# A change to a kernel

A Trainium2 kernel in Tile. Each change is traced through the code before it is run; then its result is given, and at the end why.

## The inputs

From the reference program:

~~~python
D_MODEL = 1024
BATCH = 1
SEQ = 2048
DEPTH = 1
DEC_BATCH = 1
DEC_SEQ = 512
PAST_LEN = 128
GRID_W = 64
Q_BLOCK = 128
ROPE_THETA = 10000.0
EPS = 1e-6
A_HEADS = 8
A_KV_HEADS = 2
A_HEAD_DIM = 64
A_WIDTH = A_HEADS * A_HEAD_DIM
B_HEADS = 8
B_NOPE = 64
B_ROPE = 32
B_V = 64
B_Q_RANK = 384
B_KV_RANK = 256
B_WIDTH = B_HEADS * B_V
IN_SIZES = (A_HEADS * A_HEAD_DIM, A_KV_HEADS * A_HEAD_DIM, A_KV_HEADS * A_HEAD_DIM, A_WIDTH,
            B_Q_RANK, B_KV_RANK, B_ROPE, B_WIDTH, D_MODEL, D_MODEL)
IN_WIDTH = sum(IN_SIZES)
kernel_name = 'hybrid_gqa_mla_encoder'
_drawn_inputs = setup_inputs
def setup_inputs(seed: int = 0) -> dict:
    key = jax.random.key(seed)
    ks = jax.random.split(key, 20)
    f32 = jnp.float32
    def nrm(k, shape, s):
        return jax.random.normal(k, shape, f32) * s
    def gain(k, d):
        return 1.0 + 0.02 * jax.random.normal(k, (DEPTH, d), f32)
    return {
        'x_prompt': jax.random.normal(ks[0], (BATCH, SEQ, D_MODEL), f32),
        'x_sample': jax.random.normal(ks[1], (DEC_BATCH, DEC_SEQ, D_MODEL), f32),
        'c_prompt': jax.random.normal(ks[2], (BATCH, D_MODEL), f32),
        'c_sample': jax.random.normal(ks[3], (DEC_BATCH, D_MODEL), f32),
        'ada_w': nrm(ks[4], (DEPTH, D_MODEL, 3 * D_MODEL), 0.2 * D_MODEL ** -0.5),
        'ada_b': nrm(ks[5], (DEPTH, 3 * D_MODEL), 0.02),
        'pre_norm_g': gain(ks[6], D_MODEL),
        'post_norm_g': gain(ks[7], D_MODEL),
        'w_in': nrm(ks[8], (DEPTH, D_MODEL, IN_WIDTH), D_MODEL ** -0.5),
        'a_q_norm_g': gain(ks[9], A_HEAD_DIM),
        'a_k_norm_g': gain(ks[10], A_HEAD_DIM),
        'b_q_norm_g': gain(ks[11], B_Q_RANK),
        'b_q_up': nrm(ks[12], (DEPTH, B_Q_RANK, B_HEADS * (B_NOPE + B_ROPE)), B_Q_RANK ** -0.5),
        'b_kv_norm_g': gain(ks[13], B_KV_RANK),
        'b_kv_up': nrm(ks[14], (DEPTH, B_KV_RANK, B_HEADS * (B_NOPE + B_V)), B_KV_RANK ** -0.5),
        'a_out': nrm(ks[15], (DEPTH, A_WIDTH, D_MODEL), A_WIDTH ** -0.5),
        'b_out': nrm(ks[16], (DEPTH, B_WIDTH, D_MODEL), B_WIDTH ** -0.5),
        'w_o': nrm(ks[17], (DEPTH, D_MODEL, D_MODEL), D_MODEL ** -0.5),
    }
def setup_inputs(seed=0):
    import zlib
    import numpy as np
    out = dict(_drawn_inputs(seed))
    spreads = {}
    factors = {'pre_norm_g': 8.0,
     'post_norm_g': 8.0,
     'a_q_norm_g': 8.0,
     'a_k_norm_g': 8.0,
     'b_q_norm_g': 8.0,
     'b_kv_norm_g': 8.0}
    for name, (base, spread) in spreads.items():
        noise = np.random.default_rng([zlib.crc32(name.encode()), seed]).standard_normal(out[name].shape)
        drawn = base * np.exp(spread * noise) if base else spread * noise
        out[name] = jnp.asarray(drawn.astype(out[name].dtype))
    for name, factor in factors.items():
        out[name] = (out[name] * factor).astype(out[name].dtype)
    return out
~~~

## The kernel

This version passes the check below. Parts that the changes do not touch are left out, as marked.

~~~python
import numpy as np
import concourse.bass as bass
import concourse.tile as tile
from concourse import mybir
from concourse.masks import make_identity
F32 = mybir.dt.float32
F32R = mybir.dt.float32r
AF = mybir.ActivationFunctionType
ALU = mybir.AluOpType
AX = mybir.AxisListType
PSUM = bass.MemoryType.PSUM
DRAM = bass.MemoryType.DRAM
P = 128
D = 1024
KD = D // P
NP_TOK = 2048
NS_TOK = 512
NTOK = NP_TOK + NS_TOK
CH = 512
NCH = NTOK // CH
# ... lines 21 to 23 left out
C_AQ, C_AG, C_BQ, C_BKV, C_BG = 0, 768, 1280, 1664, 1952
def emit(tc, x_prompt, x_sample, c_prompt, c_sample, ada_w, ada_b, pre_g, post_g, w_in,
         aq_g, ak_g, bq_g, b_q_up, bkv_g, b_kv_up, a_out, b_out, w_o, tab_a, tab_b,
# ... lines 27 to 29 left out
    def nm(s):
        uid[0] += 1
        return f"{s}_{uid[0]}"
    def dma(out, in_):
        nc.sync.dma_start(out=out, in_=in_)
    def x_rows(t0, n):
        if t0 < NP_TOK:
            return x_prompt[0, t0:t0 + n, :]
        return x_sample[0, t0 - NP_TOK:t0 - NP_TOK + n, :]
    def y_rows(t0, n):
        if t0 < NP_TOK:
            return y_prompt[0, t0:t0 + n, :]
        return y_sample[0, t0 - NP_TOK:t0 - NP_TOK + n, :]
    def f32(ap):
        return ap.bitcast(F32)
    def split(src, h, l):
        nc.scalar.copy(out=h, in_=src)
        nc.vector.tensor_tensor(out=l, in0=src, in1=f32(h), op=ALU.subtract)
    def rstd(pool, ss, n, width):
        r = pool.tile([P, width], F32, tag="rs", name=nm("rs"), bufs=4)
        nc.gpsimd.tensor_scalar(out=r, in0=ss, scalar1=1.0 / n, scalar2=EPS, op0=ALU.mult, op1=ALU.add)
# ... lines 51 to 53 left out
    def rope(pool, ps3, cc, ss, H, d, r, out3):
        hf = d // 2
        t1 = pool.tile([P, H, d], F32, tag="rp1", name=nm("rp1"), bufs=2)
        t2 = pool.tile([P, H, d], F32, tag="rp2", name=nm("rp2"), bufs=2)
        def bc(a, w):
            return a.unsqueeze(1).to_broadcast([P, H, w])
        nc.vector.tensor_tensor(out=t1, in0=ps3, in1=bc(cc, d), op=ALU.mult)
        nc.vector.tensor_tensor(out=t2[:, :, 0:hf], in0=ps3[:, :, hf:d], in1=bc(ss[:, 0:hf], hf), op=ALU.mult)
        nc.vector.tensor_tensor(out=t2[:, :, hf:d], in0=ps3[:, :, 0:hf], in1=bc(ss[:, hf:d], hf), op=ALU.mult)
        if r is None:
            nc.vector.tensor_tensor(out=out3, in0=t1, in1=t2, op=ALU.add)
        else:
            nc.vector.tensor_tensor(out=t1, in0=t1, in1=t2, op=ALU.add)
            nc.vector.tensor_tensor(out=out3, in0=t1, in1=r.unsqueeze(2).to_broadcast([P, H, d]), op=ALU.mult)
    dram_cm = tc.tile_pool(name="dram", bufs=1, space=DRAM)
    const_cm = tc.tile_pool(name="const", bufs=1)
    with dram_cm as dram, const_cm as const:
        def dt(name, *shape):
            return dram.tile(list(shape), F32, name=name)
        aq_s = [dt(f"aq{s}", 4, P, NTOK) for s in "hl"]
        ak_s = [dt(f"ak{s}", P, NTOK) for s in "hl"]
        va_s = dt("va", NTOK, 2, P)
        lq_s = [dt(f"lq{s}", 3, P, NTOK) for s in "hl"]
        lk_s = [dt(f"lk{s}", 2, P, NTOK) for s in "hl"]
        kr_s = [dt(f"kr{s}", 32, NTOK) for s in "hl"]
        bqn_s = [dt(f"bqn{s}", 4, P, NTOK) for s in "hl"]
        bqr_s = [dt(f"bqr{s}", 256, NTOK) for s in "hl"]
        bkn_s = [dt(f"bkn{s}", 4, P, NTOK) for s in "hl"]
        vb_s = dt("vb", NTOK, 8, P)
# ... lines 83 to 89 stand in the diff
        ident = const.tile([P, P], F32, name="ident")
        make_identity(nc, ident)
        mhalf = const.tile([P, 8], F32, name="mhalf")
        nc.gpsimd.memset(mhalf, -0.5)
# ... lines 94 to 99 stand in the diff
    def __init__(self, d):
        self.__dict__.update(d)
def in_proj(tc, nc, env):
    e = NS(env)
    dma, nm, split, rope, f32 = e.dma, e.nm, e.split, e.rope, e.f32
    with tc.tile_pool(name="ip", bufs=1, side="left") as ip, \
            tc.tile_pool(name="ip_ps", bufs=1, space=PSUM) as pp:
        def mm_bank():
            return pp.tile([P, CH], F32, tag="mm", name=nm("mm"), bufs=5)
        def tr_bank():
            return pp.tile([P, CH], F32, tag="tr", name=nm("tr"), bufs=3)
        xt = {}
        def load_x(c):
            tiles = []
            for tt in range(4):
                t = ip.tile([P, D], F32, tag="x", name=nm("x"), bufs=7)
                dma(t, e.x_rows(c * CH + tt * P, P))
                tiles.append(t)
            xt[c] = tiles
        load_x(0)
        vec = ip.tile([56, P], F32, name="vec")
        dma(vec[0:8, :], e.c_prompt[0].rearrange("(k p) -> k p", p=P))
# ... lines 122 to 126 left out
        nc.tensor.transpose(out=vps[:, 0:56], in_=vec, identity=e.ident[0:56, 0:56])
# ... lines 128 to 131 left out
        nc.vector.tensor_scalar(out=cs, in0=cs, scalar1=1.0, scalar2=None, op0=ALU.add)
        nc.vector.reciprocal(out=cs, in_=cs)
        nc.vector.tensor_tensor(out=cs, in0=cs, in1=vecT[:, 0:16], op=ALU.mult)
        csv = cs.rearrange("p (g k) -> p k g", k=8)
        def ada_third(third):
            mps = mm_bank()
            for k in range(KD):
                w = ip.tile([P, 4, 384], F32, tag="wraw", name=nm("wada"), bufs=2)
                wv = w.rearrange("p a b -> p (a b)")[:, 0:D]
                dma(wv, e.ada_w[0, k * P:(k + 1) * P, third * D:(third + 1) * D])
# ... lines 142 to 148 left out
        m1 = ada_third(1)
        nc.vector.tensor_tensor(out=e.av, in0=m1, in1=bvec(40), op=ALU.add)
        nc.vector.tensor_scalar(out=e.av, in0=e.av, scalar1=1.0, scalar2=None, op0=ALU.add)
        nc.vector.tensor_tensor(out=e.av, in0=e.av, in1=bvec(16), op=ALU.mult)
        m0 = ada_third(0)
        nc.vector.tensor_tensor(out=e.bv, in0=m0, in1=bvec(32), op=ALU.add)
# ... lines 155 to 162 left out
        for c in range(4):
            ta = ip.tile([P, 4, P], F32, tag="ta", name=nm("ta"), bufs=1)
            dma(ta, e.tab_a[c * CH:(c + 1) * CH, :].rearrange("(t p) d -> p t d", p=P))
            tb = ip.tile([P, 4, 256], F32, tag="tab", name=nm("tb"), bufs=2)
            def gb(g, a, b):
                return g[:, a:b].unsqueeze(1).to_broadcast([P, 4, b - a])
            for i, g in enumerate((gq, gk)):
                o = 128 * i
                nc.vector.tensor_tensor(out=tb[:, :, o:o + 64], in0=ta[:, :, 0:64], in1=gb(g, 0, 64), op=ALU.mult)
                nc.vector.tensor_tensor(out=tb[:, :, o + 64:o + 96], in0=ta[:, :, 64:96], in1=gb(g, 32, 64), op=ALU.mult)
                nc.vector.tensor_tensor(out=tb[:, :, o + 96:o + 128], in0=ta[:, :, 96:128], in1=gb(g, 0, 32), op=ALU.mult)
            dma(e.tabs[c * CH:(c + 1) * CH, :].rearrange("(t p) d -> p t d", p=P), tb)
        hts = {}
        def prep(c):
# ... lines 177 to 180 left out
            for t in tiles:
                junk = ip.tile([P, D], F32, tag="junk", name=nm("junk"), bufs=1)
                ss = ip.tile([P, 1], F32, tag="ss1", name=nm("ss1"), bufs=4)
                nc.scalar.activation(out=junk, in_=t, func=AF.Square, accum_out=ss)
                r = e.rstd(ip, ss, D, 1)
                nc.vector.tensor_scalar(out=t, in0=t, scalar1=r, scalar2=None, op0=ALU.mult)
            hh = ip.tile([P, KD, CH], F32R, tag="hh", name=nm("hh"), bufs=2)
            hl = ip.tile([P, KD, CH], F32R, tag="hl", name=nm("hl"), bufs=2)
            for k in range(KD):
                ps = tr_bank()
                for tt in range(4):
                    nc.tensor.transpose(out=ps[:, tt * P:(tt + 1) * P], in_=tiles[tt][:, k * P:(k + 1) * P],
                                        identity=e.ident)
                nc.scalar.activation(out=ps, in_=ps, func=AF.Identity, scale=e.av[:, k, g:g + 1],
                                     bias=e.bv[:, k, g:g + 1])
                split(ps, hh[:, k, :], hl[:, k, :])
            hts[c] = (hh, hl)
        def load_w(c0, n):
            out = []
            for kh in range(2):
                raw = ip.tile([P, 4, 384], F32, tag="wraw", name=nm("wraw"), bufs=2)
# ... lines 202 to 208 left out
        def tm_mm(w, n, c, tt):
            ps = mm_bank()
            hh, hl = hts[c]
# ... lines 212 to 220 left out
        def heads_stat(ps, H):
# ... lines 222 to 224 left out
            nc.vector.tensor_reduce(out=ss[:, 0:H], in_=sq[:, 0:H * 64].rearrange("p (h d) -> p h d", d=64),
                                    axis=AX.X, op=ALU.add)
# ... lines 227 to 241 left out
        def proc_a1(w, c):
            tb = ip.tile([P, 4, 256], F32, tag="tab", name=nm("tab"), bufs=2)
# ... lines 244 to 253 left out
            for hp in range(3):
                to_fm(tiles, hp * P, P, [s[hp, :, c * CH:(c + 1) * CH] for s in e.aq_s])
        def proc_a2(w, c):
            tb = tab.pop(c)
            tiles = []
            for tt in range(4):
                ps = tm_mm(w, 384, c, tt)
                r = heads_stat(ps, 4)
                o = rot_tile()
                for i in range(2):
                    sl = slice(128 * i, 128 * i + 128)
                    rope(ip, ps[:, sl].rearrange("p (h d) -> p h d", d=64), tb[:, tt, 128 * i:128 * i + 64],
                         tb[:, tt, 128 * i + 64:128 * i + 128], 2, 64, r[:, 2 * i:2 * i + 2],
                         o[:, sl].rearrange("p (h d) -> p h d", d=64))
                v = ip.tile([P, 2, 2, 64], F32R, tag="va", name=nm("va"), bufs=2)
                split(ps[:, 256:384].rearrange("p (g d) -> p g d", d=64), v[:, :, 0, :], v[:, :, 1, :])
                t0 = c * CH + tt * P
                dma(e.va_s[t0:t0 + P], f32(v).rearrange("p g s d -> p g (s d)"))
                tiles.append(o)
            to_fm(tiles, 0, P, [s[3, :, c * CH:(c + 1) * CH] for s in e.aq_s])
            to_fm(tiles, P, P, [s[:, c * CH:(c + 1) * CH] for s in e.ak_s])
# ... lines 275 to 280 left out
        def proc_b1(w, c):
            tiles = []
            for tt in range(4):
                ps = tm_mm(w, 384, c, tt)
                o = rot_tile()
                lat_norm(ps, 384, gbq, o)
                tiles.append(o)
            for k in range(3):
                to_fm(tiles, k * P, P, [s[k, :, c * CH:(c + 1) * CH] for s in e.lq_s])
        def proc_b2(w, c):
            tb = ip.tile([P, 4, 64], F32, tag="tbb", name=nm("tbb"), bufs=2)
            dma(tb, e.tab_b[tok0(c):tok0(c) + CH, :].rearrange("(t p) d -> p t d", p=P))
            tiles = []
            for tt in range(4):
                ps = tm_mm(w, 288, c, tt)
                o = rot_tile()
                lat_norm(ps, 256, gbk, o[:, 0:256])
                rope(ip, ps[:, 256:288].rearrange("p (h d) -> p h d", d=32), tb[:, tt, 0:32], tb[:, tt, 32:64],
                     1, 32, None, o[:, 256:288].rearrange("p (h d) -> p h d", d=32))
                tiles.append(o)
            for k in range(2):
                to_fm(tiles, k * P, P, [s[k, :, c * CH:(c + 1) * CH] for s in e.lk_s])
            to_fm(tiles, 256, 32, [s[:, c * CH:(c + 1) * CH] for s in e.kr_s])
        def gate_group(c0, n):
            def proc(w, c):
                hh, hl = hts[c]
                for f in range(n // P):
# ... lines 308 to 310 left out
                    for k in range(KD):
                        wh, wl = (a[:, k % 4, f * P:(f + 1) * P] for a in w[k // 4])
                        for lt, rt in ((wh, hh), (wh, hl), (wl, hh)):
                            nc.tensor.matmul(ps, lhsT=lt, rhs=rt[:, k, :], start=(i == 0), stop=(i == 23))
# ... lines 315 to 317 left out
                    if col < C_BG:
                        dst = e.g_s[0][(col - C_AG) // P]
                    elif col < C_BG + 512:
                        dst = e.g_s[1][(col - C_BG) // P]
                    else:
                        j = (col - C_BG - 512) // P
                        dst = e.m_s[j // 8][j % 8]
                    if col < C_BG + 512:
                        nc.vector.tensor_tensor(out=g, in0=ps, in1=g, op=ALU.mult)
                    dma(dst[:, c * CH:(c + 1) * CH], g)
# ... lines 328 to 330 left out
        for i in range(7):
            n = 384 if i < 6 else 256
            groups.append((C_BG + 384 * i, n, gate_group(C_BG + 384 * i, n)))
        sets = [(0, 1), (2, 3), (4,)]
        for c in sets[0]:
            prep(c)
        for si, cset in enumerate(sets):
            for gi, (c0, n, proc) in enumerate(groups):
                w = load_w(c0, n)
                for ci, c in enumerate(cset):
                    proc(w, c)
                    if gi == len(groups) - 1 and si + 1 < len(sets) and ci < len(sets[si + 1]):
                        prep(sets[si + 1][ci])
            if si == 0:
                m2 = ada_third(2)
                gpf = ip.tile([P, 2, 8], F32, name="gpf")
                nc.vector.tensor_tensor(out=gpf.rearrange("p g f -> p f g"), in0=m2, in1=bvec(48), op=ALU.add)
                nc.vector.tensor_tensor(out=gpf, in0=gpf, in1=vecT[:, 24:32].unsqueeze(1).to_broadcast([P, 2, 8]),
                                        op=ALU.mult)
                gps = tr_bank()
                nc.tensor.transpose(out=gps[0:16, 0:P], in_=gpf.rearrange("p g f -> p (g f)"), identity=e.ident)
# ... lines 352 to 366 stand in the diff
        nc.vector.memset(f32(k3a), 0.0)
# ... lines 368 to 479 stand in the diff
                return kcur["v"]
# ... lines 481 to 525 stand in the diff
                for i in range(2):
                    dma(f32(j.q1[64 * i:64 * i + 64, :]), src[0])
                dma(f32(j.qz[0:64, :]), src[1])
                j.qm, j.km = j.q1, j.k1
                j.passes = lambda ks: ((j.k1[:, ks], j.q1), (j.k2[:, ks], j.qz))
                j.scale = SC_A
# ... lines 532 to 539 stand in the diff
                dma(f32(j.q2[0:64, :]), qn[1])
                for t in (j.qm, j.q2):
                    for i in range(2):
                        dma(f32(t[64 + 32 * i:96 + 32 * i, :]), qr[0])
                dma(f32(j.qz[0:32, :]), qr[1])
                j.km = j.k2
# ... lines 546 to 575 stand in the diff
                ks = slice(kt * P, (kt + 1) * P)
                st = pp.tile([P, CH], F32, tag="st", name=nm("st"), bufs=3)
                ps = j.passes(ks)
                for i, (a, b) in enumerate(ps):
                    nc.tensor.matmul(st, lhsT=a, rhs=b, start=(i == 0), stop=(i == len(ps) - 1))
                if kt % 2 == 0:
                    hs.append(at.tile([P, 2, CH], F32R, tag="ph", name=nm("ph"), bufs=3))
# ... lines 583 to 656 stand in the diff
    nc.scalar.copy(out=dst[0][:, k, :], in_=raw)
    nc.gpsimd.tensor_tensor(out=dst[1][:, k, :], in0=raw, in1=e.f32(dst[0][:, k, :]), op=ALU.subtract)
def tail(tc, nc, env, wt_):
# ... lines 660 to 668 stand in the diff
        gp = None
        for t0 in range(0, NTOK, T):
            sl = slice(t0, t0 + T)
            if t0 in (0, NP_TOK):
                gp = tl.tile([P, D], F32, tag="gp", name=nm("gp"), bufs=1)
                g = 0 if t0 == 0 else 1
                dma(gp, e.gp_s[8 * g:8 * g + 8, :].rearrange("f p -> (f p)").partition_broadcast(P))
            y = []
            for br in range(2):
                o = tl.tile([P, 4, T], F32, tag="o", name=nm("o"), bufs=2)
                gt = tl.tile([P, 4, T], F32, tag="g", name=nm("g"), bufs=1)
                dma(o, e.o_s[br][:, :, sl].rearrange("k p t -> p k t"))
                dma(gt, e.g_s[br][:, :, sl].rearrange("k p t -> p k t"))
                rt = tl.tile([P, 4, T], F32, tag="rt", name=nm("rt"), bufs=1)
                c, u0 = t0 // CH, t0 % CH
                rsv = e.rsum[br][c].rearrange("(k two) t -> two k t", two=2)
                for i in range(2):
                    dma(rt[64 * i:64 * i + 64], rsv[i, :, u0:u0 + T].partition_broadcast(64))
                nc.gpsimd.tensor_tensor(out=gt, in0=gt, in1=rt, op=ALU.mult)
                nc.gpsimd.tensor_tensor(out=o, in0=o, in1=gt, op=ALU.mult)
                h = tl.tile([P, 4, T], F32R, tag=f"yh{br}", name=nm("yh"), bufs=1)
                l = tl.tile([P, 4, T], F32R, tag=f"yl{br}", name=nm("yl"), bufs=1)
                split(o, h, l)
                y.append((h, l))
            mh = tl.tile([P, KD, T], F32R, tag="mh", name=nm("mh"), bufs=1)
            ml = tl.tile([P, KD, T], F32R, tag="ml", name=nm("ml"), bufs=1)
            for d in range(KD):
                mt = tl.tile([P, 2, T], F32, tag="mt", name=nm("mt"), bufs=3)
                for br in range(2):
                    dma(mt[:, br, :], e.m_s[br][d, :, sl])
                ps = pp.tile([P, 2, T], F32, tag="ab", name=nm("ab"), bufs=3)
                for br in range(2):
                    i = 0
                    for k in range(4):
                        wh, wl = (w[:, k, d * P:(d + 1) * P] for w in wab[br])
                        yh, yl = (a[:, k, :] for a in y[br])
                        for a, b in ((wh, yh), (wh, yl), (wl, yh)):
                            nc.tensor.matmul(ps[:, br, :], lhsT=a, rhs=b, start=(i == 0), stop=(i == 11))
                            i += 1
                nc.vector.tensor_tensor(out=mt, in0=ps, in1=mt, op=ALU.mult)
                nc.gpsimd.tensor_tensor(out=mt[:, 0, :], in0=mt[:, 0, :], in1=mt[:, 1, :], op=ALU.add)
                split(mt[:, 0, :], mh[:, d, :], ml[:, d, :])
            for tt in range(T // P):
                xt = tl.tile([P, D], F32, tag="x", name=nm("x"), bufs=2)
                dma(xt, e.x_rows(t0 + tt * P, P))
                ts = slice(tt * P, (tt + 1) * P)
                ss = tl.tile([P, 2], F32, tag="ss", name=nm("ss"), bufs=2)
                zs = []
                for hf in range(2):
                    fs = slice(hf * CH, (hf + 1) * CH)
                    z = pp.tile([P, CH], F32, tag="z", name=nm("z"), bufs=4)
                    i = 0
                    for k in range(KD):
                        for a, b in ((mh, wo[0]), (mh, wo[1]), (ml, wo[0])):
                            nc.tensor.matmul(z, lhsT=a[:, k, ts], rhs=b[:, k, fs], start=(i == 0), stop=(i == 23))
                            i += 1
                    junk = tl.tile([P, CH], F32, tag="t", name=nm("junk"), bufs=2)
                    nc.scalar.activation(out=junk, in_=z, func=AF.Square, accum_out=ss[:, hf:hf + 1])
                    zs.append(z)
                sm = tl.tile([P, 1], F32, tag="sm", name=nm("sm"), bufs=2)
                nc.gpsimd.tensor_tensor(out=sm, in0=ss[:, 0:1], in1=ss[:, 1:2], op=ALU.add)
                r = e.rstd(tl, sm, D, 1)
                for hf in range(2):
                    fs = slice(hf * CH, (hf + 1) * CH)
                    t = tl.tile([P, CH], F32, tag="t", name=nm("t"), bufs=2)
                    nc.vector.scalar_tensor_tensor(out=t, in0=zs[hf], scalar=r, in1=gp[:, fs], op0=ALU.mult, op1=ALU.mult)
                    nc.gpsimd.tensor_tensor(out=xt[:, fs], in0=xt[:, fs], in1=t, op=ALU.add)
                dma(e.y_rows(t0 + tt * P, P), xt)
    wt_cm.__exit__(None, None, None)
_INS = ['x_prompt', 'x_sample', 'c_prompt', 'c_sample', 'ada_w', 'ada_b', 'pre_norm_g', 'post_norm_g', 'w_in',
        'a_q_norm_g', 'a_k_norm_g', 'b_q_norm_g', 'b_q_up', 'b_kv_norm_g', 'b_kv_up', 'a_out', 'b_out', 'w_o']
_OUTS = [((1, NP_TOK, D), 'float32'), ((1, NS_TOK, D), 'float32')]
def rope_table(n, d):
# ... lines 742 to 747 left out
    ang = np.concatenate([row[:, None] * inv, col[:, None] * inv], axis=-1)
    c, s = np.cos(ang), np.sin(ang)
    return np.ascontiguousarray(np.concatenate([c, c, -s, s], axis=-1).astype(np.float32))
def kernel(**inputs):
# ... lines 752 to 755 left out
    for name in _INS:
        a = np.ascontiguousarray(inputs[name])
        arrays[f"in_{name}"] = a
        args.append(nc.dram_tensor(f"in_{name}", a.shape, mybir.dt.from_np(a.dtype), kind="ExternalInput").ap())
    for name, d in (("tab_a", 64), ("tab_b", 32)):
        a = rope_table(NP_TOK, d)
        arrays[name] = a
        args.append(nc.dram_tensor(name, a.shape, mybir.dt.from_np(a.dtype), kind="ExternalInput").ap())
    for i, (shape, dtype) in enumerate(_OUTS):
        args.append(nc.dram_tensor(f"out_{i}", shape, mybir.dt.from_np(np.dtype(dtype)), kind="ExternalOutput").ap())
# ... lines 766 to 769 left out
~~~

## The check

Each version is built for the chip and then run in the instruction-level simulator with its race detector on. The run must end, and the outputs must be finite and agree with the reference within bounds. A version can fail by a data race, a semaphore race, a deadlock, NaN or inf, wrong values, a read of memory that it has not written, or a refusal by the build. The simulator fills memory that was never written with NaN and refuses most reads of bytes that still belong to an earlier tile. Tile gives a tile its slot at its first write; tiles of one tag take their slots in the order in which the code first writes them, while other ready work may be reordered; a deadlock over slots is found when the kernel is built.

## Change 1, to the kernel above

~~~diff
--- before.py
+++ after.py
@@ -83,7 +83,7 @@
         g_s = [dt("ga", 4, P, NTOK), dt("gb", 4, P, NTOK)]
         m_s = [dt("ma", 8, P, NTOK), dt("mb", 8, P, NTOK)]
         o_s = [dt("oa", 4, P, NTOK), dt("ob", 4, P, NTOK)]
-        sums = [dt("sa", NCH, 8, CH), dt("sb", NCH, 8, CH)]
+        sums = [dt("sa", NCH, 2, 8, CH), dt("sb", NCH, 2, 8, CH)]
         rsum = [dt("ra", NCH, 8, CH), dt("rb", NCH, 8, CH)]
         tabs = dt("tabs", NP_TOK, 256)
         gp_s = dt("gps", 16, P)
@@ -94,6 +94,7 @@
         av = const.tile([P, 8, 2], F32, name="av")
         bv = const.tile([P, 8, 2], F32, name="bv")
         in_proj(tc, nc, locals())
+        up_proj(tc, nc, locals())
         wt = attention(tc, nc, locals())
         tail(tc, nc, locals(), wt)
 class NS:
@@ -352,15 +353,101 @@
                 gpr = ip.tile([16, P], F32, name="gpr")
                 nc.vector.tensor_copy(out=gpr, in_=gps[0:16, 0:P])
                 dma(e.gp_s, gpr)
+def up_proj(tc, nc, env):
+    e = NS(env)
+    dma, nm, split, rope, f32 = e.dma, e.nm, e.split, e.rope, e.f32
+    with tc.tile_pool(name="up", bufs=1, side="right", reuse_waits="tile") as up, \
+            tc.tile_pool(name="up_ps", bufs=1, space=PSUM, reuse_waits="tile") as pp:
+        def bank():
+            return pp.tile([P, CH], F32, tag="u", name=nm("u"), bufs=5)
+        wq_n = [up.tile([P, 3, CH], F32R, name=f"wqn{s}") for s in "hl"]
+        wq_r = [up.tile([P, 3, 256], F32R, name=f"wqr{s}") for s in "hl"]
+        wk_n = [up.tile([P, 2, CH], F32R, name=f"wkn{s}") for s in "hl"]
+        wk_v = [up.tile([P, 2, CH], F32R, name=f"wkv{s}") for s in "hl"]
+        for k in range(2):
+            raw = up.tile([P, 1024], F32, tag="uraw", name=nm("uraw"), bufs=1)
+            dma(raw, e.b_kv_up[0, k * P:(k + 1) * P, :])
+            rv = raw.rearrange("p (h e) -> p h e", e=128)
+            for dst, a, b in ((wk_n, 0, 64), (wk_v, 64, 128)):
+                d0, d1 = (t[:, k, :].rearrange("p (h d) -> p h d", h=8) for t in dst)
+                split(rv[:, :, a:b], d0, d1)
+        for k in range(3):
+            raw = up.tile([P, 1024], F32, tag="uraw", name=nm("uraw"), bufs=1)
+            dma(raw[:, 0:768], e.b_q_up[0, k * P:(k + 1) * P, :])
+            rv = raw[:, 0:768].rearrange("p (h e) -> p h e", e=96)
+            for dst, a, b in ((wq_n, 0, 64), (wq_r, 64, 96)):
+                d0, d1 = (t[:, k, :].rearrange("p (h d) -> p h d", h=8) for t in dst)
+                split(rv[:, :, a:b], d0, d1)
+        def mm3(ps, nk, st, mv):
+            i = 0
+            for k in range(nk):
+                for a, b in ((0, 0), (0, 1), (1, 0)):
+                    nc.tensor.matmul(ps, lhsT=st(a, k), rhs=mv(b, k), start=(i == 0), stop=(i == 3 * nk - 1))
+                    i += 1
+        def out_fm(ps, dst):
+            h = up.tile([P, CH], F32R, tag="uh", name=nm("uh"), bufs=2)
+            l = up.tile([P, CH], F32R, tag="ul", name=nm("ul"), bufs=2)
+            split(ps, h, l)
+            dma(dst[0], f32(h))
+            dma(dst[1], f32(l))
+        for c in range(NCH):
+            sl = slice(c * CH, (c + 1) * CH)
+            lq = [up.tile([P, 3, CH], F32R, tag=f"lq{s}", name=nm("lq"), bufs=1) for s in "hl"]
+            lk = [up.tile([P, 2, CH], F32R, tag=f"lk{s}", name=nm("lk"), bufs=1) for s in "hl"]
+            for s in range(2):
+                dma(f32(lk[s]), e.lk_s[s][:, :, sl].rearrange("k p t -> p k t"))
+                dma(f32(lq[s]), e.lq_s[s][:, :, sl].rearrange("k p t -> p k t"))
+            tb = up.tile([P, 4, 64], F32, tag="utb", name=nm("utb"), bufs=1)
+            t0 = (c % 4) * CH
+            dma(tb, e.tab_b[t0:t0 + CH, :].rearrange("(t p) d -> p t d", p=P))
+            for hp in range(4):
+                fs = slice(hp * P, (hp + 1) * P)
+                ps = bank()
+                mm3(ps, 2, lambda a, k: wk_n[a][:, k, fs], lambda b, k: lk[b][:, k, :])
+                out_fm(ps, [s[hp, :, sl] for s in e.bkn_s])
+            for tt in range(4):
+                ts = slice(tt * P, (tt + 1) * P)
+                ps = bank()
+                mm3(ps, 2, lambda a, k: lk[a][:, k, ts], lambda b, k: wk_v[b][:, k, :])
+                v = up.tile([P, 8, 2, 64], F32R, tag="uv", name=nm("uv"), bufs=2)
+                split(ps.rearrange("p (h d) -> p h d", d=64), v[:, :, 0, :], v[:, :, 1, :])
+                a = c * CH + tt * P
+                dma(e.vb_s[a:a + P], f32(v).rearrange("p h s d -> p h (s d)"))
+            for hp in range(4):
+                fs = slice(hp * P, (hp + 1) * P)
+                ps = bank()
+                mm3(ps, 3, lambda a, k: wq_n[a][:, k, fs], lambda b, k: lq[b][:, k, :])
+                out_fm(ps, [s[hp, :, sl] for s in e.bqn_s])
+            rts = []
+            for tt in range(4):
+                ts = slice(tt * P, (tt + 1) * P)
+                ps = bank()
+                mm3(ps[:, 0:256], 3, lambda a, k: lq[a][:, k, ts], lambda b, k: wq_r[b][:, k, :])
+                rt = up.tile([P, 256], F32, tag="urt", name=nm("urt"), bufs=4)
+                rope(up, ps[:, 0:256].rearrange("p (h d) -> p h d", d=32), tb[:, tt, 0:32], tb[:, tt, 32:64],
+                     8, 32, None, rt.rearrange("p (h d) -> p h d", d=32))
+                rts.append(rt)
+            for q in range(2):
+                ps = bank()
+                for tt in range(4):
+                    nc.tensor.transpose(out=ps[:, tt * P:(tt + 1) * P], in_=rts[tt][:, q * P:(q + 1) * P],
+                                        identity=e.ident)
+                out_fm(ps, [s[q * P:(q + 1) * P, sl] for s in e.bqr_s])
+class Job:
+    pass
+LEAD = 4
 def attention(tc, nc, env):
     e = NS(env)
-    dma, nm, split, rope, f32 = e.dma, e.nm, e.split, e.rope, e.f32
-    up_cm = tc.tile_pool(name="up", bufs=1, side="right", reuse_waits="tile")
-    up = up_cm.__enter__()
+    dma, nm, f32 = e.dma, e.nm, e.f32
     with tc.tile_pool(name="at", bufs=1, side="left", reuse_waits="tile") as at, \
             tc.tile_pool(name="at_ps", bufs=1, space=PSUM, reuse_waits="tile") as pp:
-        def misc():
-            return pp.tile([P, CH], F32, tag="misc", name=nm("misc"), bufs=1)
+        def pv_bank():
+            return pp.tile([P, CH], F32, tag="pv", name=nm("pv"), bufs=3)
+        def mp_bank():
+            return pp.tile([P, CH], F32, tag="mp", name=nm("mp"), bufs=2)
+        wt_cm = tc.tile_pool(name="wt", bufs=1, side="right", reuse_waits="tile")
+        wt = wt_cm.__enter__()
+        wa = load_ab(nc, e, wt, wt, e.a_out, "wa")
         onesr = at.tile([P, 64], F32R, name="onesr")
         nc.vector.memset(f32(onesr), 1.0)
         k3a = at.tile([P, NTOK], F32R, name="k3a")
@@ -368,112 +455,17 @@
         nc.vector.memset(f32(k3a[64:65, :]), 1.0)
         k3s = [k3a[:, 0:NP_TOK], k3a[:, NP_TOK:NTOK]]
         qzs = []
-        for i in range(2):
+        for i in range(3):
             qz = at.tile([P, CH], F32R, name=f"qz{i}")
             nc.vector.memset(f32(qz), 0.0)
             qzs.append(qz)
-        vts = []
-        for i in range(2):
-            v = at.tile([P, 16, 192], F32R, name=f"vt{i}")
-            nc.gpsimd.memset(f32(v[:, :, 0:64]), 1.0)
-            vts.append(v)
-        wq_n = [up.tile([P, 3, CH], F32R, name=f"wqn{s}") for s in "hl"]
-        wq_r = [up.tile([P, 3, 256], F32R, name=f"wqr{s}") for s in "hl"]
-        wk_n = [up.tile([P, 2, CH], F32R, name=f"wkn{s}") for s in "hl"]
-        wk_v = [up.tile([P, 2, CH], F32R, name=f"wkv{s}") for s in "hl"]
-        def load_up_w():
-            for k in range(3):
-                raw = up.tile([P, 1024], F32, tag="uraw", name=nm("uraw"), bufs=1)
-                dma(raw[:, 0:768], e.b_q_up[0, k * P:(k + 1) * P, :])
-                rv = raw[:, 0:768].rearrange("p (h e) -> p h e", e=96)
-                for dst, a, b in ((wq_n, 0, 64), (wq_r, 64, 96)):
-                    d0, d1 = (t[:, k, :].rearrange("p (h d) -> p h d", h=8) for t in dst)
-                    split(rv[:, :, a:b], d0, d1)
-            for k in range(2):
-                raw = up.tile([P, 1024], F32, tag="uraw", name=nm("uraw"), bufs=1)
-                dma(raw, e.b_kv_up[0, k * P:(k + 1) * P, :])
-                rv = raw.rearrange("p (h e) -> p h e", e=128)
-                for dst, a, b in ((wk_n, 0, 64), (wk_v, 64, 128)):
-                    d0, d1 = (t[:, k, :].rearrange("p (h d) -> p h d", h=8) for t in dst)
-                    split(rv[:, :, a:b], d0, d1)
-        def mm3(ps, pairs):
-            n = len(pairs)
-            for i, (a, b) in enumerate(pairs):
-                nc.tensor.matmul(ps, lhsT=a, rhs=b, start=(i == 0), stop=(i == n - 1))
-        def up_tasks():
-            for c in range(NCH):
-                sl = slice(c * CH, (c + 1) * CH)
-                lq = [up.tile([P, 3, CH], F32R, tag=f"lq{s}", name=nm("lq"), bufs=1) for s in "hl"]
-                lk = [up.tile([P, 2, CH], F32R, tag=f"lk{s}", name=nm("lk"), bufs=1) for s in "hl"]
-                for s in range(2):
-                    dma(f32(lq[s]), e.lq_s[s][:, :, sl].rearrange("k p t -> p k t"))
-                    dma(f32(lk[s]), e.lk_s[s][:, :, sl].rearrange("k p t -> p k t"))
-                tb = up.tile([P, 4, 64], F32, tag="utb", name=nm("utb"), bufs=1)
-                t0 = (c % 4) * CH
-                dma(tb, e.tab_b[t0:t0 + CH, :].rearrange("(t p) d -> p t d", p=P))
-                def out_fm(ps, dst):
-                    h = up.tile([P, CH], F32R, tag="uh", name=nm("uh"), bufs=2)
-                    l = up.tile([P, CH], F32R, tag="ul", name=nm("ul"), bufs=2)
-                    split(ps, h, l)
-                    dma(dst[0], f32(h))
-                    dma(dst[1], f32(l))
-                for hp in range(4):
-                    fs = slice(hp * P, (hp + 1) * P)
-                    ps = misc()
-                    pr = []
-                    for k in range(2):
-                        pr += [(wk_n[0][:, k, fs], lk[0][:, k, :]), (wk_n[0][:, k, fs], lk[1][:, k, :]),
-                               (wk_n[1][:, k, fs], lk[0][:, k, :])]
-                    mm3(ps, pr)
-                    out_fm(ps, [s[hp, :, sl] for s in e.bkn_s])
-                    yield
-                for tt in range(4):
-                    ts = slice(tt * P, (tt + 1) * P)
-                    ps = misc()
-                    pr = []
-                    for k in range(2):
-                        pr += [(lk[0][:, k, ts], wk_v[0][:, k, :]), (lk[0][:, k, ts], wk_v[1][:, k, :]),
-                               (lk[1][:, k, ts], wk_v[0][:, k, :])]
-                    mm3(ps, pr)
-                    v = up.tile([P, 8, 2, 64], F32R, tag="uv", name=nm("uv"), bufs=1)
-                    split(ps.rearrange("p (h d) -> p h d", d=64), v[:, :, 0, :], v[:, :, 1, :])
-                    a = c * CH + tt * P
-                    dma(e.vb_s[a:a + P], f32(v).rearrange("p h s d -> p h (s d)"))
-                    yield
-                for hp in range(4):
-                    fs = slice(hp * P, (hp + 1) * P)
-                    ps = misc()
-                    pr = []
-                    for k in range(3):
-                        pr += [(wq_n[0][:, k, fs], lq[0][:, k, :]), (wq_n[0][:, k, fs], lq[1][:, k, :]),
-                               (wq_n[1][:, k, fs], lq[0][:, k, :])]
-                    mm3(ps, pr)
-                    out_fm(ps, [s[hp, :, sl] for s in e.bqn_s])
-                    yield
-                rts = []
-                for tt in range(4):
-                    ts = slice(tt * P, (tt + 1) * P)
-                    ps = misc()
-                    pr = []
-                    for k in range(3):
-                        pr += [(lq[0][:, k, ts], wq_r[0][:, k, :]), (lq[0][:, k, ts], wq_r[1][:, k, :]),
-                               (lq[1][:, k, ts], wq_r[0][:, k, :])]
-                    mm3(ps[:, 0:256], pr)
-                    rt = up.tile([P, 256], F32, tag="urt", name=nm("urt"), bufs=4)
-                    rope(up, ps[:, 0:256].rearrange("p (h d) -> p h d", d=32), tb[:, tt, 0:32], tb[:, tt, 32:64],
-                         8, 32, None, rt.rearrange("p (h d) -> p h d", d=32))
-                    rts.append(rt)
-                    yield
-                for q in range(2):
-                    ps = misc()
-                    for tt in range(4):
-                        nc.tensor.transpose(out=ps[:, tt * P:(tt + 1) * P], in_=rts[tt][:, q * P:(q + 1) * P],
-                                            identity=e.ident)
-                    out_fm(ps, [s[q * P:(q + 1) * P, sl] for s in e.bqr_s])
-                    yield
-        class Job:
-            pass
-        kcur = {}
+        vts = [[], []]
+        for smp, n, m in ((0, 16, 2), (1, 4, 3)):
+            for i in range(m):
+                v = at.tile([P, n, 192], F32R, name=f"vt{smp}{i}")
+                nc.vector.memset(f32(v[:, :, 0:64]), 1.0)
+                vts[smp].append(v)
+        kcur = {"n": [0, 0]}
         def load_k(br, kv, smp):
             key = (br, kv, smp)
             if kcur.get("key") == key:
@@ -481,45 +473,43 @@
             t0, n = (NP_TOK, NS_TOK) if smp else (0, NP_TOK)
             nk = n // P
             sl = slice(t0, t0 + n)
-            k1 = at.tile([P, NP_TOK], F32R, tag="k1", name=nm("k1"), bufs=2)
-            k2 = at.tile([P, NP_TOK], F32R, tag="k2", name=nm("k2"), bufs=2)
-            vt = vts[load_k.i % 2]
-            load_k.i += 1
+            k1 = at.tile([P, n], F32R, tag=f"k1{smp}", name=nm("k1"), bufs=2 + smp)
+            k2 = at.tile([P, n], F32R, tag=f"k2{smp}", name=nm("k2"), bufs=2 + smp)
+            vt = vts[smp][kcur["n"][smp] % len(vts[smp])]
+            kcur["n"][smp] += 1
             rows = slice(64 * (kv % 2), 64 * (kv % 2) + 64)
             if br == 0:
                 nc.vector.memset(f32(k2[64:128, 0:n]), 0.0)
                 nc.vector.memset(f32(k2[64:65, 0:n]), 1.0)
                 for s in range(2):
-                    dma(f32(k1[64 * s:64 * s + 64, 0:n]), e.ak_s[s][rows, sl])
-                dma(f32(k2[0:64, 0:n]), e.ak_s[0][rows, sl])
+                    dma(f32(k1[64 * s:64 * s + 64, :]), e.ak_s[s][rows, sl])
+                dma(f32(k2[0:64, :]), e.ak_s[0][rows, sl])
                 vsrc = e.va_s[sl, kv, :]
             else:
                 for s in range(2):
-                    dma(f32(k1[64 * s:64 * s + 64, 0:n]), e.bkn_s[s][kv // 2, rows, sl])
-                dma(f32(k2[0:64, 0:n]), e.bkn_s[0][kv // 2, rows, sl])
+                    dma(f32(k1[64 * s:64 * s + 64, :]), e.bkn_s[s][kv // 2, rows, sl])
+                dma(f32(k2[0:64, :]), e.bkn_s[0][kv // 2, rows, sl])
                 for s in range(2):
-                    dma(f32(k2[64 + 32 * s:96 + 32 * s, 0:n]), e.kr_s[s][:, sl])
+                    dma(f32(k2[64 + 32 * s:96 + 32 * s, :]), e.kr_s[s][:, sl])
                 vsrc = e.vb_s[sl, kv, :]
-            dma(f32(vt[:, 0:nk, 64:192]), vsrc.rearrange("(t p) d -> p t d", p=P))
+            dma(f32(vt[:, :, 64:192]), vsrc.rearrange("(t p) d -> p t d", p=P))
             if br == 1 and ("k3", smp) not in kcur:
                 dma(f32(k3s[smp][0:32, :]), e.kr_s[0][:, sl])
                 kcur["k3", smp] = True
             kcur["key"] = key
             kcur["v"] = (k1, k2, vt)
             return kcur["v"]
-        load_k.i = 0
-        def start(br, h, c):
+        def start(i, br, h, c):
             j = Job()
             j.br, j.h, j.c = br, h, c
-            smp = c == 4
+            smp = int(c == 4)
             j.nk = (NS_TOK if smp else NP_TOK) // P
             j.nc = j.nk // 4
             j.k1, j.k2, j.vt = load_k(br, h // 4 if br == 0 else h, smp)
             sl = slice(c * CH, (c + 1) * CH)
             rows = slice(64 * (h % 2), 64 * (h % 2) + 64)
-            j.q1 = at.tile([P, CH], F32R, tag="q1", name=nm("q1"), bufs=2)
-            j.qz = qzs[start.i % 2]
-            start.i += 1
+            j.q1 = at.tile([P, CH], F32R, tag="q1", name=nm("q1"), bufs=3)
+            j.qz = qzs[i % 3]
             j.mrow = j.qz[64:65, :]
             if br == 0:
                 src = [s[h // 2, rows, sl] for s in e.aq_s]
@@ -532,8 +522,8 @@
             else:
                 qn = [s[h // 2, rows, sl] for s in e.bqn_s]
                 qr = [s[32 * h:32 * h + 32, sl] for s in e.bqr_s]
-                j.qm = at.tile([P, CH], F32R, tag="qm", name=nm("qm"), bufs=2)
-                j.q2 = at.tile([P, CH], F32R, tag="q2", name=nm("q2"), bufs=2)
+                j.qm = at.tile([P, CH], F32R, tag="qm", name=nm("qm"), bufs=3)
+                j.q2 = at.tile([P, CH], F32R, tag="q2", name=nm("q2"), bufs=3)
                 for i in range(2):
                     dma(f32(j.q1[64 * i:64 * i + 64, :]), qn[0])
                 dma(f32(j.qm[0:64, :]), qn[0])
@@ -546,30 +536,33 @@
                 j.k3 = k3s[smp]
                 j.passes = lambda ks: ((j.k1[:, ks], j.q1), (j.k2[:, ks], j.q2), (j.k3[:, ks], j.qz))
                 j.scale = SC_B
-            j.mx = at.tile([P, 4, 4], F32, tag="mx", name=nm("mx"), bufs=2)
+            j.mx = at.tile([P, 4, 4], F32, tag="mx", name=nm("mx"), bufs=3)
             return j
-        start.i = 0
-        def max_tasks(j):
-            for qt in range(4):
-                for kc in range(j.nc):
-                    ps = pp.tile([P, CH], F32, tag="mp", name=nm("mp"), bufs=2)
-                    nc.tensor.matmul(ps, lhsT=j.qm[:, qt * P:(qt + 1) * P], rhs=j.km[:, kc * CH:(kc + 1) * CH],
-                                     start=True, stop=True)
-                    nc.vector.tensor_reduce(out=j.mx[:, qt, kc:kc + 1], in_=ps, axis=AX.X, op=ALU.max)
-                    yield
-            if j.nc > 1:
-                m = at.tile([P, 4], F32, tag="m1", name=nm("m1"), bufs=2)
-                nc.vector.tensor_reduce(out=m, in_=j.mx, axis=AX.X, op=ALU.max)
-            else:
-                m = j.mx[:, :, 0]
-            ps = misc()
-            for qt in range(4):
-                nc.tensor.transpose(out=ps[0:1, qt * P:(qt + 1) * P], in_=m[:, qt:qt + 1], identity=e.ident)
-            nc.scalar.mul(out=j.mrow, in_=ps[0:1, :], mul=-1.0)
-            yield
-        def main_tasks(j):
-            X = pp.tile([P, CH], F32, tag="X", name=nm("X"), bufs=1)
-            Y = pp.tile([P, CH], F32, tag="Y", name=nm("Y"), bufs=1)
+        def max_stream(specs, jobs):
+            for i, sp in enumerate(specs):
+                j = start(i, *sp)
+                jobs.append(j)
+                for qt in range(4):
+                    for kc in range(j.nc):
+                        ps = mp_bank()
+                        nc.tensor.matmul(ps, lhsT=j.qm[:, qt * P:(qt + 1) * P], rhs=j.km[:, kc * CH:(kc + 1) * CH],
+                                         start=True, stop=True)
+                        nc.vector.tensor_reduce(out=j.mx[:, qt, kc:kc + 1], in_=ps, axis=AX.X, op=ALU.max)
+                        if (qt, kc) != (3, j.nc - 1):
+                            yield
+                if j.nc > 1:
+                    m = at.tile([P, 4], F32, tag="m1", name=nm("m1"), bufs=2)
+                    nc.vector.tensor_reduce(out=m, in_=j.mx, axis=AX.X, op=ALU.max)
+                else:
+                    m = j.mx[:, :, 0]
+                ps = mp_bank()
+                for qt in range(4):
+                    nc.tensor.transpose(out=ps[0:1, qt * P:(qt + 1) * P], in_=m[:, qt:qt + 1], identity=e.ident)
+                nc.scalar.mul(out=j.mrow, in_=ps[0:1, :], mul=-1.0)
+                yield
+        def main(j, tick):
+            X = pv_bank()
+            Y = pv_bank()
             acc = at.tile([P, 2, CH], F32, tag="acc", name=nm("acc"), bufs=2)
             hs = []
             for kt in range(j.nk):
@@ -583,74 +576,57 @@
                 h = hs[-1][:, kt % 2, :]
                 nc.scalar.activation(out=h, in_=st, func=AF.Exp, scale=j.scale)
                 nc.scalar.activation(out=st, in_=st, func=AF.Exp, scale=j.scale)
-                l = at.tile([P, CH], F32R, tag="pl", name=nm("pl"), bufs=3)
+                l = at.tile([P, CH], F32R, tag="pl", name=nm("pl"), bufs=4)
                 nc.vector.tensor_tensor(out=l, in0=st, in1=f32(h), op=ALU.subtract)
                 a, b = kt == 0, kt == j.nk - 1
                 nc.tensor.matmul(X, lhsT=j.vt[:, kt, 64:192], rhs=h, start=a, stop=b)
                 nc.tensor.matmul(Y, lhsT=j.vt[:, kt, 0:128], rhs=l, start=a, stop=b)
                 if kt % 2 == 1 and kt > 1:
                     nc.gpsimd.tensor_tensor(out=acc, in0=f32(hs[0]) if kt == 3 else acc, in1=f32(hs[-1]), op=ALU.add)
-                yield
-            xs = at.tile([P, CH], F32, tag="xs", name=nm("xs"), bufs=1)
+                tick()
+            xs = at.tile([P, CH], F32, tag="xs", name=nm("xs"), bufs=2)
             ys = at.tile([P, CH], F32, tag="ys", name=nm("ys"), bufs=2)
+            nc.scalar.copy(out=xs, in_=X)
             nc.scalar.copy(out=ys, in_=Y)
-            nc.scalar.copy(out=xs, in_=X)
             nc.gpsimd.tensor_tensor(out=acc[:, 0, :], in0=acc[:, 0, :], in1=acc[:, 1, :], op=ALU.add)
             ah = at.tile([P, CH], F32R, tag="ah", name=nm("ah"), bufs=1)
             al = at.tile([P, CH], F32R, tag="al", name=nm("al"), bufs=1)
             nc.scalar.copy(out=ah, in_=acc[:, 0, :])
             nc.gpsimd.tensor_tensor(out=al, in0=acc[:, 0, :], in1=f32(ah), op=ALU.subtract)
-            Z = misc()
+            Z = mp_bank()
             nc.tensor.matmul(Z[0:64, :], lhsT=onesr, rhs=ah, start=True, stop=False)
             nc.tensor.matmul(Z[0:64, :], lhsT=onesr, rhs=al, start=False, stop=True)
             s = at.tile([64, CH], F32, tag="s", name=nm("s"), bufs=1)
             o = at.tile([64, CH], F32, tag="o", name=nm("o"), bufs=1)
-            r = at.tile([1, CH], F32, tag="r", name=nm("r"), bufs=2)
+            r = at.tile([1, CH], F32, tag="r", name=nm("r"), bufs=1)
             nc.vector.tensor_tensor(out=s, in0=xs[64:128, :], in1=ys[64:128, :], op=ALU.add)
             nc.vector.tensor_tensor(out=o, in0=xs[0:64, :], in1=s, op=ALU.add)
-            nc.vector.tensor_tensor(out=r, in0=Z[0:1, :], in1=ys[0:1, :], op=ALU.add)
-            dma(e.sums[j.br][j.c, j.h:j.h + 1, :], r)
+            nc.scalar.copy(out=r, in_=Z[0:1, :])
+            sm = e.sums[j.br][j.c]
+            dma(sm[0, j.h:j.h + 1, :], r)
+            dma(sm[1, j.h:j.h + 1, :], ys[0:1, :])
             dma(e.o_s[j.br][j.h // 2, 64 * (j.h % 2):64 * (j.h % 2) + 64, j.c * CH:(j.c + 1) * CH], o)
             if j.h == 7:
-                rr = at.tile([P, 32], F32, tag="rr", name=nm("rr"), bufs=2)
-                dma(rr, e.sums[j.br][j.c].rearrange("h (i q) -> (h i) q", q=32))
-                nc.vector.reciprocal(out=rr, in_=rr)
-                dma(e.rsum[j.br][j.c].rearrange("h (i q) -> (h i) q", q=32), rr)
+                rr = at.tile([P, 2, 32], F32, tag="rr", name=nm("rr"), bufs=2)
+                dma(rr, sm.rearrange("s h (i q) -> (h i) s q", q=32))
+                nc.gpsimd.tensor_tensor(out=rr[:, 0, :], in0=rr[:, 0, :], in1=rr[:, 1, :], op=ALU.add)
+                nc.vector.reciprocal(out=rr[:, 0, :], in_=rr[:, 0, :])
+                dma(e.rsum[j.br][j.c].rearrange("h (i q) -> (h i) q", q=32), rr[:, 0, :])
         specs = [(0, h, c) for h in range(4) for c in range(4)] + [(0, h, 4) for h in range(4)]
         specs += [(0, h, c) for h in range(4, 8) for c in range(4)] + [(0, h, 4) for h in range(4, 8)]
         specs += [(1, h, 4) for h in range(8)] + [(1, h, c) for h in range(8) for c in range(4)]
-        load_up_w()
-        ups = up_tasks()
-        nxt = start(*specs[0])
-        for _ in max_tasks(nxt):
-            pass
+        jobs = []
+        stream = max_stream(specs, jobs)
+        for _ in range(16 + LEAD):
+            next(stream, None)
         for i in range(len(specs)):
-            j = nxt
-            gen = iter(())
-            if i + 1 < len(specs):
-                if specs[i + 1][0] == 1 and specs[i][0] == 0:
-                    for _ in ups:
-                        pass
-                    up_cm.__exit__(None, None, None)
-                    wt_cm = tc.tile_pool(name="wt", bufs=1, side="right", reuse_waits="tile")
-                    wt = wt_cm.__enter__()
-                    wab = load_ab(nc, e, wt)
-                nxt = start(*specs[i + 1])
-                gen = max_tasks(nxt)
-            for kt, _ in enumerate(main_tasks(j)):
-                next(gen, None)
-                if j.br == 0 and kt % 5 == 2:
-                    next(ups, None)
-            for _ in gen:
-                pass
-    return wt_cm, wt, wab
-def load_ab(nc, e, wt):
-    wab = [[wt.tile([P, 4, D], F32R, name=f"w{b}{s}") for s in "hl"] for b in "ab"]
+            main(jobs[i], lambda: next(stream, None))
+    return wt_cm, wt, wa
+def load_ab(nc, e, pool, rawpool, src, name):
+    w = [pool.tile([P, 4, D], F32R, name=f"{name}{s}") for s in "hl"]
     for k in range(4):
-        load_split(nc, e, wt, wab[0], e.a_out, k)
-    for k in range(4):
-        load_split(nc, e, wt, wab[1], e.b_out, k)
-    return wab
+        load_split(nc, e, rawpool, w, src, k)
+    return w
 def load_split(nc, e, pool, dst, src, k):
     raw = pool.tile([P, D], F32, tag="raw", name=e.nm("raw"), bufs=2)
     e.dma(raw, src[0, k * P:(k + 1) * P, :])
@@ -660,9 +636,10 @@
     e = NS(env)
     dma, nm, split, f32 = e.dma, e.nm, e.split, e.f32
     T = 256
-    wt_cm, wt, wab = wt_
+    wt_cm, wt, wa = wt_
     with tc.tile_pool(name="tl", bufs=1, side="left", reuse_waits="tile") as tl, \
             tc.tile_pool(name="tl_ps", bufs=1, space=PSUM, reuse_waits="tile") as pp:
+        wab = [wa, load_ab(nc, e, tl, wt, e.b_out, "wb")]
         wo = [tl.tile([P, KD, D], F32R, name=f"wo{s}") for s in "hl"]
         for k in range(KD):
             load_split(nc, e, wt, wo, e.w_o, k)
~~~

### Trace

1. Hunks in order.
   - `sums` gains an axis of 2.
   - `up_proj` becomes its own phase, with pools `up` and `up_ps` (tag `u`, 5 banks).
   - `attention` now has PSUM tags `pv` 3, `mp` 2 and `st` 3. Pool `wt` opens early and holds `wa`.
   - `qzs` grows to 3 fixed tiles. `vts` splits into 2 prompt and 3 sample tiles.
   - `k1`/`k2` tags become per size, with 2 or 3 slots.
   - `start` takes index `i` and uses `qzs[i % 3]`. Tags `q1`, `qm`, `q2`, `mx` get 3 slots.
   - `max_tasks` becomes one continuous `max_stream`, advanced by `tick`, 20 steps ahead of `main`.
   - `main` has `pl` 4 and `xs` 2, takes Z from `mp`, and writes two partial sums to DRAM. `rr` becomes [128, 2, 32].
   - `load_ab` splits in two, and the tail loads `wb` into `tl`.

2. `up_proj`. `bank()` is 5 banks of one kind, below 8. For nk=2, `mm3` counts i = 0..5 with stop at 3*2-1 = 5; for nk=3, stop is at 8. `out_fm` writes `uh` and `ul`, two slots each, read by two DMAs. The four `rts` use `urt` with bufs=4 and are read by the transposes of the same chunk. The scratch `bkn_s`, `bqn_s`, `bqr_s`, `vb_s` that attention reads is written here first. Nothing is circular.

3. PSUM and SBUF in attention. Banks are 3 + 2 + 3 = 8, exactly the count. SBUF per partition in bytes:
   - k tiles 32768 + 12288, vt 24576 + 9216, k3a 10240, qz 6144, q tags 18432.
   - ph 12288, acc 8192, pl 8192, xs/ys 8192, ah/al 4096, s/o/r 6144.
   - wt 40960.

   With small items the sum is about 203000 B, under roughly 208 KiB (212992 B).

4. Tail space, which is close.
   - wo 65536, wb 32768, gp 4096, o 8192, g 4096, rt 4096, yh/yl 16384, mh/ml 16384, mt 6144, x 8192, t 4096: 169984 B.
   - Adding wt 40960 gives 210944 B. The const pool and small tiles add under about 1000 B.

   The Trainium skill's SBUF page puts usable space at about 208 KiB, so it fits on the printed lines. The same weights were resident before, only divided differently between pools.

5. New sums path. `r` gets `Z[0:1, :]` by ScalarE and `ys[0:1, :]` goes out by DMA. `sm.rearrange("s h (i q) -> (h i) s q", q=32)` gives 8*16 = 128 partitions by 2 by 32, matching `rr`. GpSimd adds only SBUF operands. Both halves of all eight heads are written before the `j.h == 7` read in trace order, because heads come in order for each chunk. This is sound.

6. The stream's distance. A prompt job has nc=4. It yields 15 times in the inner loops (the last pair is skipped) and once after `nc.scalar.mul(out=j.mrow, ...)`: 16 steps. A sample job has nc=1: 3 + 1 = 4 steps. `main` ticks once per kt: 16 or 4. So the lead is constantly 20 steps. In prompt jobs that is 1.25 jobs; in sample jobs it is 5 jobs. Do three buffers cover that?

7. First trips, run by hand. The prefill of 20 steps covers all of job 0 and 4 steps of job 1. During `main(0)`, the tick after kt=k is step 21+k. Job 1 ends at step 32 (k=11) and job 2 starts at step 33 (k=12), using `qzs[2]` and the third `q1` slot. Job 3 starts at step 49, the tick of `main(1)` after kt=12, reusing `qzs[0]` after `main(0)` is fully traced. Among prompt jobs three slots are enough.

8. The first prompt-to-sample boundary. Jobs 0..15 are prompt and 16..19 are sample. Before `main(15)`, the steps done are 20 + 15*16 = 260: job 15 ended at step 256 and job 16 took 257..260. Inside `main(15)` the tick after kt=k is step 261+k. Job 17 takes 261..264. Job 18 takes 265..268, so `start(18)` is traced after kt=4 and its `mrow` write after kt=7. `main(15)` still has kt=8..15 to trace.

9. `j.qz = qzs[i % 3]`: 15 % 3 = 0 and 18 % 3 = 0, the same fixed tile. `dma(f32(j.qz[0:64, :]), src[1])` for job 18 overwrites job 15's low query half. `nc.scalar.mul(out=j.mrow, ...)` overwrites row 64. The matmuls of `main(15)` at kt=8 and later, via `(j.k2[:, ks], j.qz)`, are traced after that write. Dependencies follow trace order on this tile, so they read after job 18's `mrow`. Those would be job 18's values, if execution could arrive there.

10. Can it arrive? `mrow` of job 18 comes from the max pass of job 18, whose matmul uses `lhsT=j.qm`, and for br=0 `j.qm` is `j.q1`. `q1` has bufs=3: jobs 15, 16 and 17 hold the slots, so job 18's `q1` takes job 15's slot. It cannot be written until every reader of job 15's `q1` is done, including the kt=15 matmul `(j.k1[:, ks], j.q1)` of `main(15)`.

11. Does that matmul wait on job 18? `st` has 3 slots. The st of kt=11 needs that of kt=8 released, which needs the kt=8 group finished, including its second pass reading `j.qz`, which waits for job 18's `mrow`. So the cycle is:
   - `mrow`(18) waits for max(18).
   - max(18) waits for `q1`(18).
   - `q1`(18) waits for release of `q1`(15).
   - That release waits for kt=15 of `main(15)`.
   - kt=15 waits through the `st` slots for kt=8, which waits for `mrow`(18).

   Reordering other ready work cannot open it, since each edge is a true data dependency or a slot wait.

12. Could a left-out line break an edge? For br=0 the printed `j.qm, j.km = j.q1, j.k1` and `j.passes` fix the operands. The `qz` tile is whole in the pass, so row 64 overlaps the write. No unseen line is needed.

13. Other places. Sample `k1`/`k2` slots (3) and `vts[1]` (3) meet heads four apart in `load_k` for branch 0, so they change little there. In branch 1, jobs 40..47 each take their own K, and a lead of five jobs exceeds 3 slots, the same kind of fault later. `Z` from `mp` also queues behind stream banks, a secondary pressure.

14. Weighing. The reused `qz` alone would give wrong values. Because the `q1` slot wait closes a cycle on every schedule, and slot deadlocks are found when the kernel is built, the deadlock should be met first, at job 18 against job 15.

Verdict before the run: it deadlocks (chance of passing: 3 in 100).

### Result

The version deadlocked.

~~~text
DeadlockException: Deadlock detected!
Tile k1_4242_18531 (needed by I-18533, InstDMACopy from kernel.py::34) is waiting for a slot of tag 'k11' of pool 'at' (bufs=3); all of that tag's slots are held by k1_2873_13860, k1_4127_18134, k1_4209_18422.
Tile k2_4243_18532 (needed by I-18535, InstDMACopy from kernel.py::34) is waiting for a slot of tag 'k21' of pool 'at' (bufs=3); all of that tag's slots are held by k2_2874_13861, k2_4128_18135, k2_4210_18423.
Tile qm_4309_18744 (needed by I-18748, InstDMACopy from kernel.py::34) is waiting for a slot of tag 'qm' of pool 'at' (bufs=3); all of that tag's slots are held by qm_4212_18432, qm_4245_18540, qm_4277_18642.
Tile q2_4310_18745 (needed by I-18749, InstDMACopy from kernel.py::34) is waiting for a slot of tag 'q2' of pool 'at' (bufs=3); all of that tag's slots are held by q2_4213_18433, q2_4246_18541, q2_4278_18643.
Tile k1_4467_19263 (needed by I-19265, InstDMACopy from kernel.py::34) is waiting for a slot of tag 'k10' of pool 'at' (bufs=2); all of that tag's slots are held by k1_1801_10182, k1_2954_14143.
Tile k2_4468_19264 (needed by I-19267, InstDMACopy from kernel.py::34) is waiting for a slot of tag 'k20' of pool 'at' (bufs=2); all of that tag's slots are held by k2_1802_10183, k2_2955_14144.
Tile raw_6925_28268 (needed by I-28269, InstDMACopy from kernel.py::34) is waiting for a slot of tag 'raw' of pool 'wt' (bufs=2); all of that tag's slots are held by raw_6923_28260, raw_6924_28264.
Tile q1_2920_14017 (needed by I-14018, InstDMACopy from kernel.py::34) is waiting for a slot of tag 'q1' of pool 'at' (bufs=3); all of that tag's slots are held by q1_2802_13616, q1_2875_13868, q1_2903_13955.
Tile st_2947_14114 (needed by I-14115, InstMatmult from kernel.py::573) is waiting for a slot of tag 'st' of pool 'at_ps' (bufs=3); all of that tag's slots are held by st_2934_14070, st_2940_14088, st_2943_14101.
[cut]
~~~

## Trying a fix

Steps 8 to 11 found it: q1_2920 is job 18's, blocked by jobs 15, 16 and 17, and st_2947 (kt=11) by kt=8, 9 and 10. Step 13's K overrun shares the cause. The lead needs a bound in jobs: current plus two, matching three buffers.

~~~diff
--- before.py
+++ after.py
@@ -541,4 +541,6 @@
         def max_stream(specs, jobs):
             for i, sp in enumerate(specs):
+                while i > cur[0] + 2:
+                    yield True
                 j = start(i, *sp)
                 jobs.append(j)
@@ -617,9 +619,15 @@
         specs += [(1, h, 4) for h in range(8)] + [(1, h, c) for h in range(8) for c in range(4)]
         jobs = []
+        cur, owed = [0], [0]
         stream = max_stream(specs, jobs)
+        def tick():
+            owed[0] += 1
+            while owed[0] and next(stream, True) is None:
+                owed[0] -= 1
         for _ in range(16 + LEAD):
             next(stream, None)
         for i in range(len(specs)):
-            main(jobs[i], lambda: next(stream, None))
+            cur[0] = i
+            main(jobs[i], tick)
     return wt_cm, wt, wa
 def load_ab(nc, e, pool, rawpool, src, name):
~~~

Job i+3 now starts only after main(i) is traced, so each reused q1, qz or K tile has had its last use. Held steps stay owed: job 20 catches up in main(18), and the 20-step lead is back before main(20). Every job finishes its max pass before its main. Space and bank counts do not change. What remains is a fault in the tail or the new sums that the deadlock hid. Chance of passing: 87 in 100.

The patched version passed the check.

The run confirms that bounding the stream to two jobs past the current one lets the build finish and the outputs agree; the patched version was not run on a chip. The patch cures the fault. Among sample jobs the lead falls from five jobs to two. The 12 steps held back in `main(15)` stay owed until job 20 takes them up in `main(18)`, and the 12 held back in `main(35)` stay owed until job 48 takes them up in `main(46)`. No run separates the `q1` and `qz` clashes from the later K clash.

## Why change 1 failed

A fixed tile may be rewritten for a later job only once the last read by its earlier job has been traced; a read traced after the rewrite waits for it and gets the later job's values. A slot of a tag may be asked for sooner, since the new tile then waits for the release of the old one; it deadlocks when that release itself waits, through data or through other slots, on the later job. Both follow from Tile's trace order and slot releases.

Before the change, `nxt = start(*specs[i + 1])` and the draining `for _ in gen` kept the lead at one job, whatever its length, so two buffers sufficed.

On a chip. The build stops while the instructions are being ordered, so no program exists and nothing reaches a chip.

The trace in hindsight. Steps 8 to 11 decided it, and they hold: job 18's `mrow`, the shared `qzs[0]`, the full `q1` tag and the three `st` slots.

The second fault of steps 9 and 14, job 15 reading job 18's `qz`, is absent from the patched version, since job i+3 starts only once `main(i)` is traced; it was not run alone. Step 13 is right that a lead of five jobs overruns three K slots. The listed `k11` wait is not that overrun, though: it is job 41 waiting for job 16's tile, so it is downstream of the first deadlock. Step 4's allowance for const and small tiles rests partly on left-out lines; the patched version keeps the same tiles and fits. Step 13's `mp` pressure was not tested alone.

To carry over. When a lookahead is counted in steps and jobs differ in step count, convert it to jobs at the boundary to the shortest jobs, and compare that with the slots of each per-job tag and with any `i % n` fixed tile.
